# A change to a kernel

A Trainium2 kernel in raw Bass. Each change is traced through the code before it is run; then its result is given, and at the end why.

## The inputs

From the reference program:

~~~python
D_MODEL = 1024
BATCH = 1
SEQ = 256
DEPTH = 2
CHUNK = 64
Q_BLOCK = 128
EPS = 1e-6
N_EVEN = (DEPTH + 1) // 2
N_ODD = DEPTH // 2
A_HEADS = 8
A_NOPE = 64
A_ROPE = 32
A_V = 64
A_Q_LORA = 256
A_KV_LORA = 128
A_THETA = 10000.0
B_HEADS = 8
B_DH = 64
B_LEFT_CHUNKS = 8
B_BAND = B_LEFT_CHUNKS + 1
B_REL_CLIP = 128
EVEN_IN = A_Q_LORA + A_KV_LORA + A_ROPE + 3 * B_HEADS * B_DH
EVEN_MIX = A_HEADS * A_V + B_HEADS * B_DH
C_HEADS = 8
C_DH = 64
C_ROPE = C_DH // 4
ROPE_THETA = 500000.0
C_MIX = C_HEADS * 2 * C_DH
FF_DENSE = 2752
N_EXPERTS = 8
TOP_K = 2
FF_EXPERT = 3584
kernel_name = 'hybrid_mla_band_diffattn_moe_trunk'
_drawn_inputs = setup_inputs
def setup_inputs(seed: int = 0) -> dict:
    key = jax.random.key(seed)
    ks = iter(jax.random.split(key, 40))
    nrm = lambda shape, scale: jax.random.normal(next(ks), shape, jnp.float32) * scale
    gain = lambda shape: 1.0 + nrm(shape, 0.1)
    d = D_MODEL
    x = nrm((BATCH, SEQ, d), 1.0)
    positions = (jax.random.randint(next(ks), (BATCH, 1), 0, 8192, dtype=jnp.int32)
                 + jnp.arange(SEQ, dtype=jnp.int32)[None, :])
    return {
        'x': x,
        'positions': positions,
        'ev_norm_mix': gain((N_EVEN, d)),
        'ev_w_in': nrm((N_EVEN, d, EVEN_IN), d ** -0.5),
        'ev_g_cq': gain((N_EVEN, A_Q_LORA)),
        'ev_g_ckv': gain((N_EVEN, A_KV_LORA)),
        'ev_w_uq': nrm((N_EVEN, A_Q_LORA, A_HEADS, A_NOPE + A_ROPE), A_Q_LORA ** -0.5),
        'ev_w_ukv': nrm((N_EVEN, A_KV_LORA, A_HEADS, A_NOPE + A_V), A_KV_LORA ** -0.5),
        'ev_a_qnorm': gain((N_EVEN, A_NOPE + A_ROPE)),
        'ev_a_knorm': gain((N_EVEN, A_NOPE + A_ROPE)),
        'ev_b_qnorm': gain((N_EVEN, B_DH)),
        'ev_b_knorm': gain((N_EVEN, B_DH)),
        'ev_b_rel_bias': nrm((N_EVEN, B_HEADS, 2 * B_REL_CLIP + 1), 0.5),
        'ev_w_out': nrm((N_EVEN, EVEN_MIX, d), EVEN_MIX ** -0.5),
        'ev_norm_ff': gain((N_EVEN, d)),
        'ev_ff_gate': nrm((N_EVEN, d, FF_DENSE), d ** -0.5),
        'ev_ff_up': nrm((N_EVEN, d, FF_DENSE), d ** -0.5),
        'ev_ff_down': nrm((N_EVEN, FF_DENSE, d), FF_DENSE ** -0.5),
        'od_norm_mix': gain((N_ODD, d)),
        'od_w_qkv': nrm((N_ODD, d, 3 * C_MIX), d ** -0.5),
        'od_c_qnorm': gain((N_ODD, C_DH)),
        'od_c_knorm': gain((N_ODD, C_DH)),
        'od_lam_q1': nrm((N_ODD, C_DH), 0.1),
        'od_lam_k1': nrm((N_ODD, C_DH), 0.1),
        'od_lam_q2': nrm((N_ODD, C_DH), 0.1),
        'od_lam_k2': nrm((N_ODD, C_DH), 0.1),
        'od_c_subnorm': gain((N_ODD, 2 * C_DH)),
        'od_w_out': nrm((N_ODD, C_MIX, d), C_MIX ** -0.5),
        'od_norm_ff': gain((N_ODD, d)),
        'od_router': nrm((N_ODD, d, N_EXPERTS), d ** -0.5),
        'od_ex_gate': nrm((N_ODD, N_EXPERTS, d, FF_EXPERT), d ** -0.5),
        'od_ex_up': nrm((N_ODD, N_EXPERTS, d, FF_EXPERT), d ** -0.5),
        'od_ex_down': nrm((N_ODD, N_EXPERTS, FF_EXPERT, d), FF_EXPERT ** -0.5),
    }
def setup_inputs(seed=0):
    import zlib
    import numpy as np
    out = dict(_drawn_inputs(seed))
    spreads = {}
    factors = {'od_lam_k1': 8.0, 'od_lam_k2': 6.587}
    for name, (base, spread) in spreads.items():
        noise = np.random.default_rng([zlib.crc32(name.encode()), seed]).standard_normal(out[name].shape)
        drawn = base * np.exp(spread * noise) if base else spread * noise
        out[name] = __import__('jax').numpy.asarray(drawn.astype(out[name].dtype))
    for name, factor in factors.items():
        out[name] = (out[name] * factor).astype(out[name].dtype)
    return out
~~~

## The kernel

This version passes the check below. Parts that the changes do not touch are left out, as marked.

~~~python
import math
from contextlib import ExitStack
import numpy as np
import concourse.bass as bass
from concourse import mybir
F32 = mybir.dt.float32
F32R = mybir.dt.float32r
I32 = mybir.dt.int32
ALU = mybir.AluOpType
ACT = mybir.ActivationFunctionType
AX = mybir.AxisListType
P = 128
D = 1024
T = 256
TT = T // P
DC = D // P
CHUNK = 64
EPS = 1e-6
NEG = -1e30
A_HEADS, A_NOPE, A_ROPE, A_V, A_QL, A_KVL = 8, 64, 32, 64, 256, 128
A_QK = A_NOPE + A_ROPE
B_HEADS, B_DH, B_CLIP = 8, 64, 128
EVEN_IN = A_QL + A_KVL + A_ROPE + 3 * B_HEADS * B_DH
O_CKV = A_QL
O_KR = O_CKV + A_KVL
O_BQ = O_KR + A_ROPE
O_BK = O_BQ + B_HEADS * B_DH
O_BV = O_BK + B_HEADS * B_DH
C_HEADS, C_DH, C_ROPE = 8, 64, 16
C_MIX = C_HEADS * 2 * C_DH
# ... lines 31 to 34 left out
N = 512
RAW = 7
SPLIT = 3
UNIT = 2048
FCH = -(-FF // N)
FK = -(-FF // P)
ECH = FE // N
# ... lines 42 to 48 left out
G_AQ, G_AK, G_BQ, G_BK, G_CQ, G_CK, G_SUB = 35, 36, 37, 38, 39, 40, 41
G_ROWS = 42
# ... lines 51 to 83 left out
STREAM = weight_stream()
DENSE = len(STREAM)
EXPERT = expert_stream()
AT = {item: n for n, item in enumerate(STREAM)}
NARROW = 4
# ... lines 89 to 95 left out
    found = [m for m in range(max(0, n - RAW - NARROW), n) if raw_of(m) == raw_of(n)]
# ... lines 97 to 113 left out
def trunk(nc, w, out):
    with ExitStack() as ctx:
        ctx.enter_context(nc.allow_non_contiguous_dma(reason="short gain, position and router loads"))
        def sb(name, shape, dt=F32):
            return ctx.enter_context(nc.sbuf_tensor(name, shape, dt))
        def sem(name):
            return ctx.enter_context(nc.semaphore(name))
# ... lines 121 to 124 left out
        xT_hi = sb("xT_hi", [P, DC, T], F32R)
        xT_lo = sb("xT_lo", [P, DC, T], F32R)
        hT_hi = sb("hT_hi", [P, 4, T], F32R)
        hT_lo = sb("hT_lo", [P, 4, T], F32R)
        xs = sb("xs", [P, TT, D])
        ident = sb("ident", [P, P])
# ... lines 131 to 133 left out
        mask = sb("mask", [P, 384])
# ... lines 135 to 138 left out
        gcol = sb("gcol", [P, G_ROWS])
# ... lines 140 to 154 left out
        rs = sb("rs", [P, 80])
        negmax = sb("negmax", [P, 2 * C_HEADS, TT])
        psum_l = sb("psum_l", [P, 2 * C_HEADS, TT])
        rinv = sb("rinv", [P, 2 * C_HEADS, TT])
# ... lines 159 to 165 left out
        WORK = 13760
        with ExitStack() as dense_stage:
            work = dense_stage.enter_context(nc.sbuf_tensor("work", [P, WORK], F32))
# ... lines 169 to 179 left out
        def carve(base, at, *dims):
            n = math.prod(dims)
            assert at + n <= base.shape[1]
            v = base[:, at:at + n]
            names = "abc"[:len(dims)]
            if len(dims) == 1:
                return v
            return v.rearrange(f"p ({' '.join(names)}) -> p {' '.join(names)}",
                               **{k: d for k, d in zip(names[1:], dims[1:])})
        tail = raw[:, NARROW:RAW, :].rearrange("p a b -> p (a b)")
        u0 = carve(work, 0, TT, EVEN_IN)
        qa = carve(work, 3904, TT, A_HEADS * A_QK)
        kva = carve(work, 5440, TT, A_HEADS * (A_NOPE + A_V))
        ka = carve(work, 7488, TT, A_HEADS * A_QK)
        bias = carve(work, 9024, B_HEADS, T)
        S0 = 7
# ... lines 196 to 202 stand in the diff
        sq_b = carve(work, 11072, TT, 2 * B_HEADS * B_DH)
        sqa = carve(work, 11072, TT * A_HEADS, A_QK)
        sqk = carve(work, 11072 + 1536, TT, A_HEADS, A_NOPE)
# ... lines 206 to 213 left out
        u1 = carve(work, 0, TT, 3 * C_MIX)
# ... lines 215 to 219 left out
        pt1 = carve(work, C_MIX, 2, 384)
# ... lines 221 to 223 left out
        ps = ctx.enter_context(nc.psum_tensor("ps", [P, 8, N], F32))
# ... lines 225 to 240 left out
        unit_used = sem("unit_used")
# ... lines 242 to 248 left out
        rel_extended = sem("rel_extended")
        rel_stored = sem("rel_stored")
        bias_landed = sem("bias_landed")
# ... lines 252 to 271 left out
        proj_act = [sem("proj_act0"), sem("proj_act1")]
        proj_vec = [sem("proj_vec0"), sem("proj_vec1")]
        u_squared = sem("u_squared")
        u_sums = sem("u_sums")
        u_roots = sem("u_roots")
# ... lines 277 to 280 left out
        up_vec = sem("up_vec")
# ... lines 282 to 284 left out
        qk_normed = sem("qk_normed")
        qk_psum = sem("qk_psum")
        q_turned = sem("q_turned")
        k_turned = sem("k_turned")
        scores_psum = sem("scores_psum")
        max_ready = sem("max_ready")
        exp_done = sem("exp_done")
# ... lines 292 to 298 stand in the diff
        yT_psum = sem("yT_psum")
        yT_hi = sem("yT_hi")
        yT_ready = sem("yT_ready")
# ... lines 302 to 336 left out
        y_lo_ready = sem("y_lo_ready")
        y_psum = sem("y_psum")
# ... lines 339 to 345 stand in the diff
        def side(j):
            return slice(j % 2 * P, (j % 2 + 1) * P)
# ... lines 348 to 357 stand in the diff
        assert FF - (FCH - 1) * N <= 2 * P
        n_gains = 16
        n_rows = 9
        IN_J = -(-EVEN_IN // N)
# ... lines 362 to 364 left out
        def blocks(bank, n=4):
            return ps[:, bank, 0:n * P].rearrange("p (a b) -> p a b", b=P)
# ... lines 367 to 476 left out
        def _(act):
            chain = [0]
            def link(ins):
                chain[0] += 1
                ins.then_inc(act_chain, 1)
                act.wait_ge(act_chain, chain[0])
# ... lines 483 to 525 left out
            def norm_roots(k):
                act.wait_ge(act_chain, chain[0])
                act.activation(root[:, 2 * k:2 * k + TT], ssq[:, 2 * k:2 * k + TT], ACT.Sqrt,
                               scale=1.0 / D, bias=eps[:, 0:1]).then_inc(root_ready, 1)
            def project(kind, layer, u, total, chunks):
                for j in chunks:
                    a, m = cols(j, total)
                    n = AT[kind, j, 1]
                    split_to(n + SPLIT + 1 if kind != "in" else min(n + SPLIT + 1, AT["out0", 0, 0]))
                    if j == 0:
                        act.wait_ge(rstd_ready, 2 * layer + 1)
# ... lines 537 to 561 stand in the diff
            load_root_table()
            norm_part(0, 0)
# ... lines 564 to 588 left out
            for t in range(TT):
                for m, (a, n) in enumerate(((0, 512), (512, 256))):
                    act.activation(qa[:, t, a:a + n], ps[:, 2 * t + m, 0:n], ACT.Copy).then_inc(up_act, 1)
# ... lines 592 to 595 left out
            act.activation(sqk, kva.rearrange("p t (g d) -> p t g d", d=A_NOPE + A_V)[:, :, :, 0:A_NOPE],
                           ACT.Square).then_inc(a_squared, 1)
            split_to(AT["in", UP_AFTER, 0] + SPLIT + 1)
# ... lines 599 to 604 stand in the diff
            act.activation(sq_b, u0[:, :, O_BQ:O_BV], ACT.Square).then_inc(u_squared, 1)
            act.wait_ge(u_sums, 2)
            act.activation(rs[:, 48:80], ss[:, 48:80], ACT.Sqrt, scale=1.0 / B_DH, bias=eps[:, 0:1]).then_inc(u_roots, 1)
            project("in", 0, u0, EVEN_IN, range(UP_AFTER + 1, IN_J))
# ... lines 609 to 616 stand in the diff
            for i in range(A_HEADS + B_HEADS + TURN_LAG):
                if i in (4, 7, 10):
# ... lines 619 to 628 stand in the diff
            norm_square(1, 0)
            norm_part(6, 1)
# ... lines 631 to 635 left out
            for j in range(FCH + 1):
                for t in range(TT):
                    if j < FCH:
                        split_to(AT["gate", j, t] + SPLIT + 1)
                    if j >= 1:
                        m = cols(j - 1, FF)[1]
                        whole, s = m // P, TT * (j - 1) + t
                        bank = LAST_BANK if j == FCH and t == 1 else 3
# ... lines 644 to 668 left out
            for m in range(2):
                project("qkv", 1, u1, 3 * C_MIX, range(2 * m, 2 * m + 2))
                act.wait_ge(proj_vec[1], 2 * m + 2)
                act.wait_ge(proj_act[1], 2 * m + 2)
# ... lines 673 to 675 left out
                act.activation(part_groups(rs, m), part_groups(ss, m), ACT.Sqrt, scale=1.0 / C_DH, bias=eps[:, 0:1]).then_inc(u_roots, 1)
            project("qkv", 1, u1, 3 * C_MIX, range(4, QKV_J))
            for t in range(TT):
# ... lines 679 to 685 stand in the diff
                act.activation(half_heads(rs, half), half_heads(ss, half), ACT.Sqrt, scale=1.0 / (2 * C_DH), bias=eps[:, 0:1]).then_inc(o_roots, 1)
            for i in range(C_HEADS + TURN_LAG):
                if i < C_HEADS:
                    for m in range(2):
                        exponentials(2 * i + m, A_HEADS + B_HEADS + 2 * i + m, s1, (2 * i + m) % S1)
                if i == C_HEADS:
                    load_root_table()
# ... lines 693 to 704 stand in the diff
                act.wait_ge(landed[r], i * (16 * len(EXPERT) // RAW) + 16 * (DENSE_LANDINGS[r] + q // RAW + 1))
                act.wait_ge(unit_used, i * len(EXPERT) + DENSE + q - SPLIT + 1)
                act.activation(w_hi[:, (DENSE + q) % SPLIT, :], raw[:, r, :], ACT.Copy).then_inc(hi_ready, 1)
            def gathered_hi(p, half):
                act.wait_ge(gather_psum, 4 * p + 2 * half + 1)
                bank = GATHER_BANK[2 * half]
                act.activation(xT_hi[:, 4 * half:4 * half + 4, :], ps[:, bank:bank + 2, :].rearrange("p b (c n) -> p (b c) n", n=T),
                               ACT.Copy).then_inc(x_hi_ready, 1)
            def gathered_lo(p, half):
                act.wait_ge(gather_psum, 4 * p + 2 * half + 2)
                bank = GATHER_BANK[2 * half + 1]
# ... lines 716 to 812 left out
        def _(dve):
            chain = [0]
            def link(ins):
                chain[0] += 1
                ins.then_inc(vec_chain, 1)
                dve.wait_ge(vec_chain, chain[0])
# ... lines 819 to 885 left out
            def copy_out(kind, layer, u, total, j):
# ... lines 887 to 889 left out
                dve.wait_ge(unit_used, AT[kind, j, 1] + 1)
                dve.tensor_scalar(u[:, 1, a:a + m], ps[:, 5 + 2 * (j % 2), 0:m], rstd[:, 4 * layer + 1:4 * layer + 2], None,
                                  ALU.mult).then_inc(proj_vec[layer], 1)
            def rotate(x1, x2, cos, sin, tmp):
                dve.tensor_tensor(tmp[0], x1, cos, ALU.mult)
                dve.tensor_tensor(tmp[1], x2, sin, ALU.mult)
                dve.tensor_tensor(tmp[2], x2, cos, ALU.mult)
# ... lines 897 to 929 stand in the diff
            norm_scale(0, G_MIX0, 0, 0)
# ... lines 931 to 959 left out
            for part in (TURN_2, TURN_3):
                link(dve.scalar_tensor_tensor(out=trig[:, :, :, :], in0=turns[:, :, :, :], scalar=-part,
# ... lines 962 to 971 stand in the diff
                ins = dve.tensor_tensor(lamv[:, 2 * m, :], lamv[:, 2 * m, :], lamv[:, 2 * m + 1, :], ALU.mult)
# ... lines 973 to 986 left out
            for t in range(TT):
                dve.tensor_scalar(u0[:, t, 0:O_CKV], u0[:, t, 0:O_CKV], rs[:, t:t + 1], None, ALU.mult)
                dve.tensor_scalar(u0[:, t, O_CKV:O_KR], u0[:, t, O_CKV:O_KR], rs[:, 2 + t:3 + t], None, ALU.mult).then_inc(c_normed, 1)
# ... lines 990 to 992 left out
            for t in range(TT):
                dve.wait_ge(c_psum, t + 1)
                scale(4 + t, t, 3, G_C)
# ... lines 996 to 1005 stand in the diff
                    dve.tensor_copy(kva[:, t, m * N:(m + 1) * N], ps[:, 4 + 2 * t + m, :]).then_inc(up_vec, 1)
            split_to(AT["ukv", 0, 0] + SPLIT + 1)
            dve.wait_ge(a_squared, 1)
            dve.tensor_reduce(ss[:, 0:16], sqa[:, :, 0:A_NOPE], AX.X, ALU.add)
            dve.tensor_reduce(ss[:, 16:32].rearrange("p (t g) -> p t g", t=TT), sqk, AX.X, ALU.add)
            dve.tensor_reduce(ss[:, 32:48], sqa[:, :, A_NOPE:A_QK], AX.X, ALU.add).then_inc(a_sums, 1)
# ... lines 1012 to 1036 left out
            dve.tensor_copy(kh[:, :, :, A_NOPE:A_QK], kr.unsqueeze(2).to_broadcast([P, TT, A_HEADS, A_ROPE])).then_inc(qk_normed, 1)
            dve.wait_ge(u_squared, 2)
# ... lines 1039 to 1063 stand in the diff
            out0 = AT["out0", 0, 0]
            for u in range(A_HEADS + B_HEADS):
                if u in (6, 9, 12):
                    split_to(out0 + u // 3 - 1)
# ... lines 1068 to 1084 stand in the diff
            for j in range(FCH + 1):
                for t in range(TT):
                    if j < FCH:
                        split_to(AT["gate", j, t] + SPLIT + 1)
                    if j >= 1:
                        m = cols(j - 1, FF)[1]
                        whole, s = m // P, TT * (j - 1) + t
                        bank = LAST_BANK if j == FCH and t == 1 else 3
# ... lines 1093 to 1148 left out
            for i in range(C_HEADS + DIFF_LAG):
# ... lines 1150 to 1153 left out
                if i == C_HEADS // 2:
                    split_to(AT["out1", 0, 0] + 2)
# ... lines 1156 to 1162 stand in the diff
                dve.wait_ge(o_squared, half + 1)
                dve.tensor_reduce(half_heads(ss, half), squares, AX.X, ALU.add).then_inc(o_sums, 1)
                dve.wait_ge(o_roots, half + 1)
                link(dve.reciprocal(half_heads(rs, half), half_heads(rs, half)))
                r = half_heads(rs, half)
# ... lines 1168 to 1178 stand in the diff
                k = (DENSE + q) % SPLIT
                dve.tensor_tensor(w_lo[:, k, :], raw[:, raw_of(DENSE + q), :], w_hi[:, k, :].bitcast(F32),
                                  ALU.subtract).then_inc(lo_ready, 1)
# ... lines 1182 to 1365 left out
        def _(pe):
            def split(n):
                pe.wait_ge(lo_ready, n + 1)
                k = {"uq": 2, "ukv": 1, "out0": 2, "out1": 2, "down": 2}.get(STREAM[n][0], 4)
                m = pieces(n)[0][2] if len(pieces(n)) == 1 else 2 * D
                return [x[:, n % SPLIT, 0:m].rearrange("p (k n) -> p k n", k=k) for x in (w_hi, w_lo)]
            def product(out, x_hi, x_lo, hi, lo, start, stop):
                pe.matmul(out, x_hi, hi, start=start, stop=False)
                pe.matmul(out, x_hi, lo, start=False, stop=False)
                return pe.matmul(out, x_lo, hi, start=False, stop=stop)
# ... lines 1376 to 1385 left out
            def last_unit(stage, k, rows, x_hi, x_lo, hi, lo, stop):
                for f in range(4):
                    t, half = quarter(f)
                    tok, col = slice(t * P, (t + 1) * P), slice(half * N, (half + 1) * N)
                    for c, r in enumerate(rows):
                        ins = product(ps[:, 4 + TT * t + half, :], x_hi[0:r, c, tok], x_lo[0:r, c, tok], hi[0:r, c, col], lo[0:r, c, col],
                                      False, c == len(rows) - 1)
                    ins.then_inc(out_psum if f < 3 else unit_used, 1)
                    if f == 2:
                        norm_turn(k, 0)
                for f in range(1, 4):
                    norm_turn(k, f)
# ... lines 1398 to 1409 left out
            def project(layer, kind, total, k, chunks):
                for j in chunks:
                    m = cols(j, total)[1]
                    for u in range(2):
# ... lines 1414 to 1417 left out
                        for t in range(TT):
# ... lines 1419 to 1424 left out
                            tok = slice(t * P, (t + 1) * P)
# ... lines 1426 to 1438 left out
            def turn_heads(f, src, rows):
                if f % 12 >= 4:
                    pe.wait_ge(k_turned if f % 2 else q_turned, f // 2 - 1)
                for n in range(4):
# ... lines 1443 to 1500 stand in the diff
                        for n in range(4):
                            t, nn = divmod(n, 2)
                            tok, col = slice(t * P, (t + 1) * P), slice(nn * N, (nn + 1) * N)
                            ins = product(ps[:, 4 + n, :], xT_hi[:, k, tok], xT_lo[:, k, tok], hi[:, c, col], lo[:, c, col],
                                          k == 0, False)
                    ins.then_inc(unit_used, 1)
# ... lines 1507 to 1525 left out
            hi, lo = split(AT["ukv", 0, 0])
# ... lines 1527 to 1532 left out
            ins.then_inc(unit_used, 1)
            project(0, "in", EVEN_IN, 0, range(UP_AFTER, IN_J))
            pe.wait_ge(qk_normed, 1)
            for t in range(TT):
                for half in range(2):
# ... lines 1538 to 1569 stand in the diff
                for n in range(-(-m // P)):
# ... lines 1571 to 1573 left out
            for j in range(FCH + 1):
                for part, kind in enumerate(("gate", "up")):
                    for u in range(2):
                        if j < FCH:
                            m = cols(j, FF)[1]
                            hi, lo = split(AT[kind, j, u])
# ... lines 1580 to 1624 left out
            pe.wait_ge(q_turned, 10)
            pe.wait_ge(k_turned, 10)
            for i in range(C_HEADS + VALUE_LAG):
                if i < C_HEADS:
                    for m in range(2):
                        r = slice(m * C_DH, (m + 1) * C_DH)
                        scores(16 + 2 * i + m, lambda t: qtc[r, i, t * P:(t + 1) * P], lambda n: ktc[r, i, 0:n])
# ... lines 1632 to 1642 stand in the diff
                pe.wait_ge(hT_copied, f + 1)
                for c in range(4 * half, 4 * half + 4):
# ... lines 1645 to 1652 left out
            def gather(r, bank, width):
                part, half = (xg_hi, xg_lo)[r % 2], r // 2
                each = N // width
                for c in range(4):
                    at = slice(c % each * width, (c % each + 1) * width)
# ... lines 1658 to 1770 left out
        def _(pool):
            pool.wait_ge(rel_extended, 1)
            pool.dma_start(rel_scratch, rel[:, :]).then_inc(rel_stored, 16)
            pool.wait_ge(rel_stored, 16)
# ... lines 1775 to 1780 stand in the diff
        'ev_a_qnorm', 'ev_a_knorm', 'ev_b_qnorm', 'ev_b_knorm', 'ev_b_rel_bias', 'ev_w_out',
# ... lines 1782 to 1800 left out
~~~

## The check

Each version is built for the chip and then run in the instruction-level simulator with its race detector on. The run must end, and the outputs must be finite and agree with the reference within bounds. A version can fail by a data race, a semaphore race, a deadlock, NaN or inf, wrong values, a read of memory that it has not written, or a refusal by the build. The simulator fills memory that was never written with NaN and refuses most reads of bytes that still belong to an earlier tile.

## Change 1, to the kernel above

~~~diff
--- before.py
+++ after.py
@@ -196,7 +196,7 @@
         s0 = carve(work, 11072, S0, 384)
         qta, kta = carve(tail, 0, A_HEADS, T), carve(tail, 2048, A_HEADS, T)
         qtb, ktb = carve(tail, 4096, B_HEADS // 2, T), carve(tail, 5120, B_HEADS // 2, T)
-        pt0 = carve(work, 7488, 2, 384)
+        pt0 = carve(work, 7488, 4, 384)
         bias_rev = carve(tail, 0, B_HEADS, T)
         rel = carve(work, 5440, 384)[0:B_HEADS, :]
         sq_c = carve(work, 11072, TT, O_BQ)
@@ -292,7 +292,9 @@
         diff_done = sem("diff_done")
         p_psum = sem("p_psum")
         p_turned = sem("p_turned")
-        p_turned_mla = sem("p_turned_mla")
+        p_normed = sem("p_normed")
+        bias_scaled = sem("bias_scaled")
+        bias_masked = sem("bias_masked")
         pv_done = sem("pv_done")
         outputs_ready = sem("outputs_ready")
         y_ready = sem("y_ready")
@@ -339,7 +341,9 @@
         scatter_psum = sem("scatter_psum")
         scatter_read = sem("scatter_read")
         stored = sem("stored")
-        SCORE_BANKS = (0, 1, 6)
+        SCORE_BANKS = ((0, 1, 6) * 4 + (1, 6, 1, 6), (0, 1, 6) * 5 + (0,))
+        TURNED_BANK = (4, 5, 4, 0)
+        PAIRS_0 = (A_HEADS + B_HEADS) // 2
         DIFF_LAG, TURN_LAG, VALUE_LAG = 2, 3, 5
         def part_groups(x, m):
             return x[:, 0:TT * 2 * C_GROUPS].rearrange("p (t g) -> p t g", t=TT)[:, :, m * C_GROUPS:(m + 1) * C_GROUPS]
@@ -348,10 +352,14 @@
         def half_heads(x, half):
             return x[:, 0:TT * C_HEADS].rearrange("p (t g) -> p t g", t=TT)[:, :, half * C_HEADS // 2:(half + 1) * C_HEADS // 2]
         def score_bank(unit):
-            return SCORE_BANKS[unit % len(SCORE_BANKS)]
-        def output_bank(layer, n):
-            per, width = (2, 2 * C_DH) if layer else (4, A_V)
-            return 4 + n // per % 2, [t * per * width + n % per * width for t in range(TT)]
+            return SCORE_BANKS[unit // 16][unit % 16]
+        def score_before(unit):
+            found = [v for v in range(unit // 16 * 16, unit) if score_bank(v) == score_bank(unit)]
+            return found[-1] if found else None
+        def output_bank(n):
+            return 4 + n // 2 % 2, [t * 4 * C_DH + n % 2 * 2 * C_DH for t in range(TT)]
+        def turned_outputs(u):
+            return ps[:, TURNED_BANK[u], :].rearrange("p (a b) -> p a b", b=T)
         GATHER_BANK = (2, 0, 2, 0)
         FIRST_BANK = (2, 0, 4, 2)
         LAST_BANK = (4 * (FCH - 1) + 1) % 3
@@ -537,25 +545,33 @@
                     act.wait_ge(unit_used, n + 1)
                     act.activation(u[:, 0, a:a + m], ps[:, 4 + 2 * (j % 2), 0:m], ACT.Copy,
                                    scale=rstd[:, 4 * layer:4 * layer + 1]).then_inc(proj_act[layer], 1)
-            def turn_q(f, dst, rows, col):
+            def scale_bias():
+                act.wait_ge(bias_landed, 16 * B_HEADS)
+                last = bias_rev[:, 0, T - 1:T]
+                keys_first = bass.AP(last.tensor, last.offset, [[last.ap[0][0], P], [T, B_HEADS], [-1, T]])
+                act.activation(bias[:, :, :], keys_first, ACT.Copy, scale=B_DH ** 0.5).then_inc(bias_scaled, 1)
+            def turn_q(f, dst, rows, col, bank=None):
                 act.wait_ge(qk_psum, f + 1)
-                act.activation(dst, blocks(f % 4)[0:rows], ACT.Copy, scale=gcol[0:rows, col:col + 1]).then_inc(q_turned, 1)
+                act.activation(dst, blocks(f % 4 if bank is None else bank)[0:rows], ACT.Copy, scale=gcol[0:rows, col:col + 1]).then_inc(q_turned, 1)
             def exponentials(u, unit, s, slot):
                 act.wait_ge(max_ready, unit + 1)
                 act.activation(s[:, slot, 0:P], s[:, slot, 0:P], ACT.Exp, scale=-1.0,
                                bias=negmax[:, u, 0:1], accum_out=psum_l[:, u, 0:1])
                 act.activation(s[:, slot, P:384], s[:, slot, P:384], ACT.Exp, scale=-1.0,
                                bias=negmax[:, u, 1:2], accum_out=psum_l[:, u, 1:2]).then_inc(exp_done, 1)
-            def turn_p(head, pt):
+            def turn_p(head, pt, slots):
                 act.wait_ge(p_psum, head + 1)
-                if head >= 2:
-                    act.wait_ge(pv_done, head - 1)
-                act.activation(pt[:, head % 2, :], ps[:, 2 + head % 2, 0:384], ACT.Copy).then_inc(p_turned, 1)
-            def turn_y(layer, half):
+                if head >= slots:
+                    act.wait_ge(pv_done, head - slots + 1)
+                act.activation(pt[:, head % slots, :], ps[:, 2 + head % 2, 0:384], ACT.Copy).then_inc(p_turned, 1)
+            def heads_hi(u):
+                act.wait_ge(pv_done, 4 * u + 4)
+                act.activation(xT_hi[:, 2 * u:2 * u + 2, :], turned_outputs(u), ACT.Copy).then_inc(yT_hi, 1)
+            def turn_y(half):
                 for t in range(TT):
                     f = 2 * half + t
-                    act.wait_ge(yT_psum, 4 * layer + f + 1)
-                    scale = 1.0 if layer == 0 else gcol[:, G_SUB:G_SUB + 1]
+                    act.wait_ge(yT_psum, f + 1)
+                    scale = gcol[:, G_SUB:G_SUB + 1]
                     act.activation(xT_hi[:, 4 * half:4 * half + 4, t * P:(t + 1) * P], blocks(f), ACT.Copy,
                                    scale=scale).then_inc(yT_hi, 1)
             act.wait_ge(consts_ready, 1)
@@ -599,6 +615,7 @@
             act.wait_ge(a_sums, 1)
             act.activation(rs[:, 0:32], ss[:, 0:32], ACT.Sqrt, scale=1.0 / A_NOPE, bias=eps[:, 0:1])
             act.activation(rs[:, 32:48], ss[:, 32:48], ACT.Sqrt, scale=1.0 / A_ROPE, bias=eps[:, 0:1]).then_inc(a_roots, 1)
+            scale_bias()
             project("in", 0, u0, EVEN_IN, [UP_AFTER])
             act.wait_ge(proj_vec[0], UP_AFTER + 1)
             act.wait_ge(proj_act[0], UP_AFTER + 1)
@@ -609,8 +626,6 @@
             for t in range(TT):
                 for half in range(2):
                     turn_q(4 * t + 2 * half, qta[0:A_QK, 4 * half:4 * half + 4, t * P:(t + 1) * P], A_QK, G_AQ)
-            for t in range(TT):
-                turn_q(8 + 2 * t, qtb[:, :, t * P:(t + 1) * P], P, G_BQ)
             act.wait_ge(lam_sums, 1)
             act.activation(lams[:, 2:4], lams[:, 0:2], ACT.Exp).then_inc(lam_exps, 1)
             out0 = AT["out0", 0, 0]
@@ -619,10 +634,14 @@
                     split_to(out0 + i // 3)
                 if i < A_HEADS + B_HEADS:
                     exponentials(i, i, s0, i % S0)
-                if i >= A_HEADS + TURN_LAG:
-                    turn_p(i - TURN_LAG, pt0)
-            turn_y(0, 0)
-            turn_y(0, 1)
+                if i in (2, 3):
+                    t = i - 2
+                    turn_q(8 + 2 * t, qtb[:, :, t * P:(t + 1) * P], P, G_BQ, 4)
+                if i >= TURN_LAG:
+                    turn_p(i - TURN_LAG, pt0, 4)
+                if i in (8, 12, 16):
+                    heads_hi(i // 4 - 2)
+            heads_hi(3)
             split_to(WIDE_FROM + SPLIT - 1)
             load_root_table()
             norm_part(6, 0)
@@ -679,7 +698,7 @@
                 for half in range(2):
                     turn_q(12 + 4 * t + 2 * half, qtc[:, 4 * half:4 * half + 4, t * P:(t + 1) * P], P, G_CQ)
             def square_outputs(half):
-                act.wait_ge(outputs_ready, 4 + 2 * half + 2)
+                act.wait_ge(outputs_ready, 2 * half + 2)
                 act.activation(sqo[:, :, half * N:(half + 1) * N], xs[:, :, half * N:(half + 1) * N], ACT.Square).then_inc(o_squared, 1)
             def output_roots(half):
                 act.wait_ge(o_sums, half + 1)
@@ -693,12 +712,12 @@
                 if i == C_HEADS + 1:
                     square_outputs(0)
                 if i >= TURN_LAG:
-                    turn_p(A_HEADS + B_HEADS + i - TURN_LAG, pt1)
+                    turn_p(A_HEADS + B_HEADS + i - TURN_LAG, pt1, 2)
             output_roots(0)
-            turn_y(1, 0)
+            turn_y(0)
             square_outputs(1)
             output_roots(1)
-            turn_y(1, 1)
+            turn_y(1)
             split_to(DENSE)
             def split_unit(i, q):
                 r = raw_of(DENSE + q)
@@ -897,33 +916,35 @@
                 link(dve.tensor_tensor(tmp[3], x1, sin, ALU.mult))
                 dve.tensor_tensor(x1, tmp[0], tmp[1], ALU.subtract)
                 link(dve.tensor_tensor(x2, tmp[2], tmp[3], ALU.add))
-            def turn_k(f, dst, rows, col):
+            def turn_k(f, dst, rows, col, bank=None):
                 dve.wait_ge(qk_psum, f + 1)
-                dve.tensor_scalar(dst, blocks(f % 4)[0:rows], gcol[0:rows, col:col + 1], None, ALU.mult).then_inc(k_turned, 1)
+                dve.tensor_scalar(dst, blocks(f % 4 if bank is None else bank)[0:rows], gcol[0:rows, col:col + 1], None, ALU.mult).then_inc(k_turned, 1)
             def scores(u, unit, s, slot, factor, added, slot_head):
                 dve.wait_ge(scores_psum, unit + 1)
                 if slot_head is not None:
                     dve.wait_ge(p_psum, slot_head + 1)
                 for t, (a, n) in enumerate(((0, P), (P, T))):
-                    ins = dve.tensor_tensor_reduce(out=s[:, slot, a:a + n], in0=ps[:, score_bank(unit % 16), a:a + n], in1=added[t],
+                    ins = dve.tensor_tensor_reduce(out=s[:, slot, a:a + n], in0=ps[:, score_bank(unit), a:a + n], in1=added[t],
                                                    scale=-factor, scalar=3e38, op0=ALU.add, op1=ALU.min, accum_out=negmax[:, u, t:t + 1])
                 ins.then_inc(max_ready, 1)
-            def turn_p(head, pt):
-                dve.wait_ge(p_psum, head + 1)
-                if head >= 2:
-                    dve.wait_ge(pv_done, head - 1)
-                dve.tensor_copy(pt[:, head % 2, :], ps[:, 2 + head % 2, 0:384]).then_inc(p_turned_mla, 1)
-            def low_y(layer, half):
+            def normalize(head):
+                dve.wait_ge(exp_done, head + 1)
+                link(dve.reciprocal(rinv[:, head, :], psum_l[:, head, :]))
+                for t, (a, n) in enumerate(((0, P), (P, T))):
+                    p = s0[:, head % S0, a:a + n]
+                    ins = dve.tensor_scalar(p, p, rinv[:, head, t:t + 1], None, ALU.mult)
+                ins.then_inc(p_normed, 1)
+            def heads_lo(u):
+                dve.wait_ge(yT_hi, u + 1)
+                dve.tensor_tensor(xT_lo[:, 2 * u:2 * u + 2, :], turned_outputs(u), xT_hi[:, 2 * u:2 * u + 2, :].bitcast(F32),
+                                  ALU.subtract).then_inc(yT_ready, 1)
+            def low_y(half):
                 for t in range(TT):
                     f = 2 * half + t
                     v = (slice(None), slice(4 * half, 4 * half + 4), slice(t * P, (t + 1) * P))
-                    dve.wait_ge(yT_hi, 4 * layer + f + 1)
-                    if layer == 0:
-                        ins = dve.tensor_tensor(xT_lo[v], blocks(f), xT_hi[v].bitcast(F32), ALU.subtract)
-                    else:
-                        ins = dve.scalar_tensor_tensor(out=xT_lo[v], in0=blocks(f), scalar=gcol[:, G_SUB:G_SUB + 1],
-                                                       in1=xT_hi[v].bitcast(F32), op0=ALU.mult, op1=ALU.subtract)
-                    ins.then_inc(yT_ready, 1)
+                    dve.wait_ge(yT_hi, 4 + f + 1)
+                    dve.scalar_tensor_tensor(out=xT_lo[v], in0=blocks(f), scalar=gcol[:, G_SUB:G_SUB + 1],
+                                             in1=xT_hi[v].bitcast(F32), op0=ALU.mult, op1=ALU.subtract).then_inc(yT_ready, 1)
             dve.wait_ge(mix_turned, 1)
             dve.tensor_copy(gcol[:, 0:DC], ps[:, 7, 0:DC]).then_inc(mix_ready, 1)
             dve.wait_ge(mix_ready, 1)
@@ -962,10 +983,6 @@
                                               in1=trig[:, :, :, :], op0=ALU.mult, op1=ALU.add))
             link(dve.tensor_scalar(trig[:, 1, :, :], trig[:, 1, :, :], math.pi / 2, None, ALU.add))
             dve.tensor_scalar(turns[:, :, :, :], trig[:, :, :, :], PI_BELOW, -PI_BELOW, ALU.min, ALU.max).then_inc(angles_ready, 1)
-            st = bias_rev.ap[0][0]
-            def reversed_keys(head, first, n):
-                last = bias_rev[:, head, T - 1 - first:T - first]
-                return bass.AP(last.tensor, last.offset, [[st, P], [-1, n]])
             split_to(SPLIT)
             dve.wait_ge(rows_landed, 16 * n_rows)
             for m in range(2):
@@ -996,10 +1013,6 @@
             for t in range(TT):
                 low_part(4 + t, cT(hT_lo, t), cT(hT_hi, t), 3).then_inc(c_ready, 1)
             project("in", 0, u0, EVEN_IN, range(1, UP_AFTER))
-            dve.wait_ge(bias_landed, 16 * B_HEADS)
-            for head in range(B_HEADS):
-                dve.scalar_tensor_tensor(out=bias[:, head, :], in0=reversed_keys(head, 0, T), scalar=B_DH ** 0.5, in1=mask[:, P:384],
-                                         op0=ALU.mult, op1=ALU.add)
             dve.wait_ge(unit_used, AT["ukv", 0, 0] + 1)
             for t in range(TT):
                 for m in range(2):
@@ -1039,25 +1052,22 @@
             dve.tensor_reduce(ss[:, 48:80].rearrange("p (t g) -> p t g", t=TT),
                               sq_b.rearrange("p t (g d) -> p t g d", d=B_DH), AX.X, ALU.add).then_inc(u_sums, 1)
             turn_mla_keys(0)
-            dve.wait_ge(u_roots, 2)
-            link(dve.reciprocal(rs[:, 48:80], rs[:, 48:80]))
-            for t in range(TT):
-                heads = u0[:, t, O_BQ:O_BV].rearrange("p (g d) -> p g d", d=B_DH)
-                ins = dve.tensor_tensor(heads, heads, rs[:, 48 + 16 * t:64 + 16 * t].unsqueeze(2).to_broadcast([P, 16, B_DH]), ALU.mult)
-            ins.then_inc(qk_normed, 1)
             turn_mla_keys(1)
             project("in", 0, u0, EVEN_IN, range(UP_AFTER + 1, IN_J))
-            for t in range(TT):
-                turn_k(8 + 2 * t + 1, ktb[:, :, t * P:(t + 1) * P], P, G_BK)
-            def head_outputs(layer, g):
-                per, width, step = (2, 2 * C_DH, 2) if layer else (4, A_V, 1)
+            def normalize_band():
+                dve.wait_ge(u_roots, 2)
+                link(dve.reciprocal(rs[:, 48:80], rs[:, 48:80]))
+                for t in range(TT):
+                    heads = u0[:, t, O_BQ:O_BV].rearrange("p (g d) -> p g d", d=B_DH)
+                    ins = dve.tensor_tensor(heads, heads, rs[:, 48 + 16 * t:64 + 16 * t].unsqueeze(2).to_broadcast([P, 16, B_DH]), ALU.mult)
+                ins.then_inc(qk_normed, 1)
+            def head_outputs(g):
+                per, width = 2, 2 * C_DH
                 first = g * per
-                dve.wait_ge(pv_done, 16 * layer + first + per)
-                if not layer:
-                    link(dve.reciprocal(rinv[:, first:first + per, :], psum_l[:, first:first + per, :]))
+                dve.wait_ge(pv_done, 16 + first + per)
                 n = per * width
-                r = rinv[:, first * step:(first + per) * step, :].rearrange("p (k s) t -> p s t k", s=step)[:, 0]
-                bank = output_bank(layer, first)[0]
+                r = rinv[:, first * 2:(first + per) * 2, :].rearrange("p (k s) t -> p s t k", s=2)[:, 0]
+                bank = output_bank(first)[0]
                 dve.tensor_tensor(xs[:, :, g * n:(g + 1) * n].rearrange("p t (k d) -> p t k d", d=width),
                                   ps[:, bank, 0:TT * n].rearrange("p (t k d) -> p t k d", t=TT, d=width),
                                   r.unsqueeze(3).to_broadcast([P, TT, per, width]), ALU.mult).then_inc(outputs_ready, 1)
@@ -1068,17 +1078,24 @@
                 if u < A_HEADS:
                     added, factor = (mask[:, 0:P], mask[:, P:384]), A_QK ** -0.5
                 else:
+                    if u == A_HEADS:
+                        dve.wait_ge(bias_masked, 1)
                     row = bias[:, u - A_HEADS, :]
                     added, factor = (row[:, P:T], row), B_DH ** -0.5
                 scores(u, u, s0, u % S0, factor, added, u - S0 if u >= S0 else None)
-                if TURN_LAG <= u < A_HEADS + TURN_LAG:
-                    turn_p(u - TURN_LAG, pt0)
-                if u in (10, 14):
-                    head_outputs(0, (u - 10) // 4)
-            for g in (2, 3):
-                head_outputs(0, g)
-            low_y(0, 0)
-            low_y(0, 1)
+                if u == 1:
+                    normalize_band()
+                if u >= DIFF_LAG:
+                    normalize(u - DIFF_LAG)
+                if u in (2, 3):
+                    t = u - 2
+                    turn_k(8 + 2 * t + 1, ktb[:, :, t * P:(t + 1) * P], P, G_BK, 5)
+                if u in (9, 13):
+                    heads_lo(u // 4 - 2)
+            for head in range(A_HEADS + B_HEADS - DIFF_LAG, A_HEADS + B_HEADS):
+                normalize(head)
+            heads_lo(2)
+            heads_lo(3)
             split_to(WIDE_FROM + 1)
             add_and_norm(0, AT["out0", 0, DC // 2 - 1], 1, G_FF0, 6)
             split_to(WIDE_FROM + SPLIT)
@@ -1156,7 +1173,7 @@
                 if i >= DIFF_LAG:
                     difference(i - DIFF_LAG)
                 if i in (7, 9):
-                    head_outputs(1, (i - 7) // 2)
+                    head_outputs((i - 7) // 2)
             def output_norm(half):
                 heads = xs[:, :, half * N:(half + 1) * N].rearrange("p t (g d) -> p t g d", d=2 * C_DH)
                 squares = sqo[:, :, half * N:(half + 1) * N].rearrange("p t (g d) -> p t g d", d=2 * C_DH)
@@ -1168,11 +1185,11 @@
                 dve.tensor_tensor(heads, heads, r.unsqueeze(3).to_broadcast([P, TT, C_HEADS // 2, 2 * C_DH]), ALU.mult).then_inc(y_ready, 1)
             output_norm(0)
             for g in (2, 3):
-                head_outputs(1, g)
-            low_y(1, 0)
+                head_outputs(g)
+            low_y(0)
             split_to(AT["out1", 0, 0] + 3)
             output_norm(1)
-            low_y(1, 1)
+            low_y(1)
             split_to(DENSE)
             def split_unit(i, q):
                 dve.wait_ge(hi_ready, i * len(EXPERT) + DENSE + q + 1)
@@ -1443,58 +1460,90 @@
                     ins = pe.transpose(ps[0:rows, f % 4, n * P:(n + 1) * P], src(n), ident[:, :])
                 ins.then_inc(qk_psum, 1)
             def scores(unit, q, k):
-                if unit % 16 >= len(SCORE_BANKS):
-                    pe.wait_ge(max_ready, unit - len(SCORE_BANKS) + 1)
-                b = score_bank(unit % 16)
+                if score_before(unit) is not None:
+                    pe.wait_ge(max_ready, score_before(unit) + 1)
+                b = score_bank(unit)
                 pe.matmul(ps[:, b, 0:P], q(0), k(P), start=True, stop=True)
                 pe.matmul(ps[:, b, P:384], q(1), k(T), start=True, stop=True).then_inc(scores_psum, 1)
-            def keep_busy(count):
+            def band_scores(first):
+                pe.wait_ge(max_ready, score_before(first + 1) + 1)
+                pair = (first - A_HEADS) // 2
+                for t, (a, n) in enumerate(((0, P), (P, T))):
+                    for m in range(2):
+                        r = slice(m * B_DH, (m + 1) * B_DH)
+                        ins = pe.matmul(ps[:, score_bank(first + m), a:a + n], qtb[r, pair, t * P:(t + 1) * P], ktb[r, pair, 0:n],
+                                        start=True, stop=True)
+                        if t == 1:
+                            ins.then_inc(scores_psum, 1)
+            def keep_busy(count, x):
                 for n in range(count):
-                    pe.matmul(ps[:, 7, :], xT_hi[:, n, 0:P], xT_hi[:, 0:2, :].rearrange("p c n -> p (c n)"), start=True, stop=True)
-            def wait_turned(head):
-                if head < A_HEADS:
-                    pe.wait_ge(p_turned_mla, head + 1)
-                else:
-                    pe.wait_ge(p_turned, head - A_HEADS + 1)
+                    pe.matmul(ps[:, 7, :], x[:, n, 0:P], x[:, 0:2, :].rearrange("p c n -> p (c n)"), start=True, stop=True)
             def turn_p(head, ready, count, s, slot):
                 pe.wait_ge(ready, count)
                 if head >= 2:
-                    wait_turned(head - 2)
+                    pe.wait_ge(p_turned, head - 1)
                 for n in range(3):
                     ins = pe.transpose(ps[:, 2 + head % 2, n * P:(n + 1) * P], s[:, slot, n * P:(n + 1) * P], ident[:, :])
                 ins.then_inc(p_psum, 1)
-            def weigh_values(layer, n, pt, v, width):
-                head = 16 * layer + n
-                bank, at = output_bank(layer, n)
-                per = 2 if layer else 4
-                wait_turned(head)
-                if n % per == 0 and n >= 2 * per:
-                    pe.wait_ge(outputs_ready, 4 * layer + n // per - 1)
+            def values_turned(c, v):
+                u = c // 2
+                pe.wait_ge(p_turned, 2 * c + 2)
+                if c == 0:
+                    pe.wait_ge(q_turned, 6)
+                if c == 2:
+                    pe.wait_ge(k_turned, 6)
+                if c == 4:
+                    pe.wait_ge(yT_ready, 1)
+                if c == 6:
+                    pe.wait_ge(max_ready, 10)
+                a = c % 2 * T
+                for t in range(TT):
+                    for m in range(2):
+                        p = pt0[:, (2 * c + m) % 4, :]
+                        rows = slice(m * A_V, (m + 1) * A_V)
+                        if t == 0:
+                            pe.matmul(ps[rows, TURNED_BANK[u], a:a + T], v(2 * c + m, 0), p[:, 0:T], start=True, stop=False)
+                        else:
+                            pe.matmul(ps[rows, TURNED_BANK[u], a + P:a + T], v(2 * c + m, 1), p[:, T:384], start=False, stop=True).then_inc(pv_done, 1)
+            def weigh_values(n, pt, v, width):
+                head = 16 + n
+                bank, at = output_bank(n)
+                pe.wait_ge(p_turned, head + 1)
+                if n % 2 == 0 and n >= 4:
+                    pe.wait_ge(outputs_ready, n // 2 - 1)
                 p = pt[:, head % 2, :]
                 out0, out1 = (ps[:, bank, a:a + width] for a in at)
                 pe.matmul(out0, p[:, 0:P], v(0), start=True, stop=True)
                 pe.matmul(out1, p[:, P:2 * P], v(0), start=True, stop=False)
                 pe.matmul(out1, p[:, 2 * P:384], v(1), start=False, stop=True).then_inc(pv_done, 1)
-            def out_projection(layer):
+            def heads_chunk(k):
+                u, c = divmod(k, 2)
+                if c == 0:
+                    pe.wait_ge(yT_ready, max(u + 1, 3))
+                hi, lo = split(AT["out0", 0, u])
+                for n in range(4):
+                    t, nn = divmod(n, 2)
+                    tok, col = slice(t * P, (t + 1) * P), slice(nn * N, (nn + 1) * N)
+                    ins = product(ps[:, 4 + n, :], xT_hi[:, k, tok], xT_lo[:, k, tok], hi[:, c, col], lo[:, c, col], k == 0, False)
+                if c:
+                    ins.then_inc(unit_used, 1)
+            def out_projection():
                 def turn(half):
-                    if layer:
-                        pe.wait_ge(y_ready, half + 1)
-                    else:
-                        pe.wait_ge(outputs_ready, 2 * half + 2)
+                    pe.wait_ge(y_ready, half + 1)
                     for t in range(TT):
                         for n in range(4):
                             c = 4 * half + n
                             ins = pe.transpose(ps[:, 2 * half + t, n * P:(n + 1) * P], xs[:, t, c * P:(c + 1) * P], ident[:, :])
                         ins.then_inc(yT_psum, 1)
                 turn(0)
-                pe.wait_ge(outputs_ready, 4 * layer + 4)
+                pe.wait_ge(outputs_ready, 4)
                 for u in range(DC // 2):
                     if u == 1:
                         turn(1)
-                    pe.wait_ge(yT_ready, 4 * layer + 2 * (u // 2) + 2)
-                    hi, lo = split(AT[f"out{layer}", 0, u])
+                    pe.wait_ge(yT_ready, 4 + 2 * (u // 2) + 2)
+                    hi, lo = split(AT["out1", 0, u])
                     if u == DC // 2 - 1:
-                        last_unit(2 * layer, 2 * layer + 1, (P, P), xT_hi[:, 2 * u:2 * u + 2, :], xT_lo[:, 2 * u:2 * u + 2, :], hi, lo, True)
+                        last_unit(2, 3, (P, P), xT_hi[:, 2 * u:2 * u + 2, :], xT_lo[:, 2 * u:2 * u + 2, :], hi, lo, True)
                         break
                     for c in range(2):
                         k = 2 * u + c
@@ -1538,32 +1587,55 @@
                     for m, src in enumerate((qa, ka)):
                         turn_heads(4 * t + 2 * half + m,
                                    lambda n: src[:, t, (4 * half + n) * A_QK:(4 * half + n + 1) * A_QK], A_QK)
-            pe.wait_ge(qk_normed, 2)
-            for t in range(TT):
+            def turn_band(t):
+                if t:
+                    pe.wait_ge(q_turned, 5)
+                    pe.wait_ge(k_turned, 5)
                 for m, first in enumerate((O_BQ, O_BK)):
-                    turn_heads(8 + 2 * t + m, lambda n: u0[:, t, first + n * P:first + (n + 1) * P], P)
-            pe.wait_ge(q_turned, 6)
-            pe.wait_ge(k_turned, 6)
-            heads = A_HEADS + B_HEADS
-            for i in range(heads + VALUE_LAG):
-                if i < A_HEADS:
-                    scores(i, lambda t: qta[0:A_QK, i, t * P:(t + 1) * P], lambda n: kta[0:A_QK, i, 0:n])
-                elif i < heads:
-                    pair, m = divmod(i - A_HEADS, 2)
-                    r = slice(m * B_DH, (m + 1) * B_DH)
-                    scores(i, lambda t: qtb[r, pair, t * P:(t + 1) * P], lambda n: ktb[r, pair, 0:n])
-                if TURN_LAG <= i < heads + TURN_LAG:
-                    n = i - TURN_LAG
-                    turn_p(n, exp_done, n + 1, s0, n % S0)
-                keep_busy(2)
-                if i >= VALUE_LAG:
-                    n = i - VALUE_LAG
-                    if n < A_HEADS:
-                        weigh_values(0, n, pt0, lambda t: kva[:, t, n * P + A_NOPE:(n + 1) * P], A_V)
-                    else:
-                        c = O_BV + (n - A_HEADS) * B_DH
-                        weigh_values(0, n, pt0, lambda t: u0[:, t, c:c + B_DH], B_DH)
-            out_projection(0)
+                    for n in range(4):
+                        ins = pe.transpose(ps[:, 4 + m, n * P:(n + 1) * P], u0[:, t, first + n * P:first + (n + 1) * P], ident[:, :])
+                    ins.then_inc(qk_psum, 1)
+            def value(head, t):
+                if head < A_HEADS:
+                    return kva[:, t, head * P + A_NOPE:(head + 1) * P]
+                a = O_BV + (head - A_HEADS) * B_DH
+                return u0[:, t, a:a + B_DH]
+            pe.wait_ge(q_turned, 4)
+            pe.wait_ge(k_turned, 4)
+            pe.wait_ge(proj_act[0], IN_J)
+            for i in range(PAIRS_0 + 2):
+                if i < A_HEADS // 2:
+                    for head in (2 * i, 2 * i + 1):
+                        scores(head, lambda t: qta[0:A_QK, head, t * P:(t + 1) * P], lambda n: kta[0:A_QK, head, 0:n])
+                elif i < PAIRS_0:
+                    if i == A_HEADS // 2:
+                        pe.wait_ge(q_turned, 6)
+                        pe.wait_ge(k_turned, 6)
+                    band_scores(2 * i)
+                if i == 2:
+                    turn_band(1)
+                for head in (2 * i - 3, 2 * i - 2):
+                    if 0 <= head < A_HEADS + B_HEADS:
+                        turn_p(head, p_normed, head + 1, s0, head % S0)
+                if i == 1:
+                    pe.wait_ge(qk_normed, 2)
+                    turn_band(0)
+                if i == 2:
+                    pe.wait_ge(proj_vec[0], IN_J)
+                if i == PAIRS_0:
+                    values_turned(i - 2, value)
+                    heads_chunk(0)
+                elif i > PAIRS_0:
+                    heads_chunk(1)
+                    values_turned(i - 2, value)
+                elif i >= 2:
+                    keep_busy(2, hT_hi)
+                    values_turned(i - 2, value)
+            for k in range(2, DC - 2):
+                heads_chunk(k)
+            pe.wait_ge(yT_ready, 4)
+            hi, lo = split(AT["out0", 0, DC // 2 - 1])
+            last_unit(0, 1, (P, P), xT_hi[:, DC - 2:DC, :], xT_lo[:, DC - 2:DC, :], hi, lo, True)
             def turn_hidden(j, t, bank):
                 m = cols(j, FF)[1]
                 pe.wait_ge(ff_prod, TT * j + t + 1)
@@ -1632,11 +1704,11 @@
                 if TURN_LAG <= i < C_HEADS + TURN_LAG:
                     n = i - TURN_LAG
                     turn_p(16 + n, diff_done, n + 1, s1, 2 * n % S1)
-                keep_busy(2)
+                keep_busy(2, xT_hi)
                 if i >= VALUE_LAG:
                     n = i - VALUE_LAG
-                    weigh_values(1, n, pt1, lambda t: u1[:, t, 2 * C_MIX + n * P:2 * C_MIX + (n + 1) * P], 2 * C_DH)
-            out_projection(1)
+                    weigh_values(n, pt1, lambda t: u1[:, t, 2 * C_MIX + n * P:2 * C_MIX + (n + 1) * P], 2 * C_DH)
+            out_projection()
             pe.wait_ge(router_ready, 1)
             for f in range(4):
                 t, half = quarter(f)
@@ -1775,6 +1847,8 @@
             for head in range(B_HEADS):
                 shifted = bass.AP(rel_scratch.tensor, head * 384 + 1, [[1, P], [1, T]])
                 pool.dma_start(bias_rev[:, head, :], shifted).then_inc(bias_landed, 16)
+            pool.wait_ge(bias_scaled, 1)
+            pool.memset(bias[0:CHUNK, :, T - CHUNK:T], NEG).then_inc(bias_masked, 1)
             pool.wait_ge(unit_used, AT["out1", 0, 0] + 1)
             pool.dma_start(gain_ff[:, :], w["od_norm_ff"][0].partition_broadcast(P)).then_inc(gain_ff_landed, 16)
 _INS = ['x', 'positions', 'ev_norm_mix', 'ev_w_in', 'ev_g_cq', 'ev_g_ckv', 'ev_w_uq', 'ev_w_ukv',
~~~

### Trace

1. The hunks in order.
 - `pt0` grows from 2 to 4 slots at `work` 7488.
 - Semaphores: `p_turned_mla` goes; `p_normed`, `bias_scaled` and `bias_masked` come.
 - `SCORE_BANKS` becomes a table per layer; `TURNED_BANK` and `PAIRS_0` are new; `output_bank` serves layer 1 only.
 - ACT: adds `scale_bias` (reads `bias_rev`, writes `bias`), banked `turn_q`, `turn_p` with slots, and `heads_hi`; `turn_y` and `outputs_ready` lose their layer-0 counts.
 - DVE: adds `normalize` and `heads_lo`; `normalize_band` moves into the loop. The bias block with `dve.wait_ge(bias_landed, 16 * B_HEADS)` is removed.
 - PE: adds `band_scores`, `values_turned`, `heads_chunk`, `turn_band` and a new pair loop.
 - Pool: memset of part of `bias`.

2. Space. `pt0` is 4*384 = 1536 words, 7488 to 9024, exactly `ka`. ACT writes it after `p_psum`, which PE increments behind its transposes of `ka`. The Trainium skill's TensorE page has matmuls complete in program order. Closed.

3. Score banks. Units 0..11 use 0,1,6 in turn; 12..15 use 1,6,1,6. `score_before(3)` = 0, so `max_ready` 1. `band_scores(8)` uses banks 6 and 0, whose predecessors are 5 and 6; it waits for 7. `band_scores(12)` uses 1 and 6, predecessors 10 and 11, waits for 12. `band_scores(14)` waits for 14. Its two heads use different row halves but different banks, so the row-tile clash on one bank does not arise. Unit 9 is the last on bank 0, and `values_turned(6)` waits `max_ready` 10. Closed.

4. Values. `p[:, 0:T]` holds keys 0..127 for queries 0..255; `p[:, T:384]` holds keys 128..255 for queries 128..255, landing in columns a+128..a+256. `start=True` for m=0 clears bits on partitions 0..63, for m=1 on 64..127, so the groups stay separate. Chunk 1's start clears bits of the bank, not chunk 0's finished data. Features come out as 128c + 64m + d, the head order that `out0` expects. Bank 4 is reused at c=4 behind `yT_ready` 1. Closed.

5. Could the engines lock up?
 - First trips: PE i=1 issues scores 2 and 3, then `turn_p(0)` on `p_normed` 1. DVE gives it at u=2, after `normalize_band` at u=1. `turn_band(0)` then gives `qk_psum` 10, which DVE wants at u=2; ACT wants 9 at i=2.
 - PE i=2: `turn_band(1)` waits turned counts 5, both available, and `qk_psum` 12 frees DVE at u=3.
 - Middle: PE i=5 needs `p_turned` 8, given by ACT at i=10 on `max_ready` 11. DVE u=10 has `scores_psum` 12 available from `band_scores(10)`. `heads_lo(0)` at u=9 waits `heads_hi(0)`, which needs `pv_done` 4 from PE i=3.
 - Last: `heads_chunk(0)` waits `yT_ready` 3, given after `normalize(15)`, whose `exp_done` 16 needs unit 15. `heads_hi(2)` needs `pv_done` 12 from c=5. c=7 needs `p_turned` 16, where ACT waits `pv_done` 12. No cycle.

6. Projection banks. Scores start after only `proj_act[0]` reaches IN_J = 4. Does `turn_band(0)` overwrite bank 5 while DVE still copies j=2? It waits `qk_normed` 2, which DVE issues behind all its projections. `keep_busy` on bank 7 comes after the `proj_vec` wait. `heads_chunk` on bank 6 is behind `yT_ready` 3, which DVE issues after `scores(15)`. Closed.

7. Counts. `yT_hi` and `yT_ready` reach 4 in layer 0; layer 1 waits 4+f+1 on `yT_hi`. `p_turned` is 16 after layer 0, and layer 1 waits head+1 from 17. `outputs_ready` and `yT_psum` now count layer 1 only and their printed waits agree. `s0` slot u%7 is rewritten behind `p_psum` u-6, the transpose of head u-7.

8. Bias values. `keys_first` starts at column 255 and steps -1 per head, the old reversal, times 8. Pool writes NEG to partitions 0..63, columns 192..255. For the first token tile `row[:, P:T]` puts that on keys 64..127; for the second, on keys 192..255. That is a chunk mask of 64. The lines filling `mask` are left out, so equality with the old mask is not printed. DVE reads after `bias_masked`, itself after `bias_scaled`. ACT reads `bias_rev` before it writes `qta` over it. GpSimd writes SBUF only, legal.

9. The removed block took a wait with it. What else did `dve.wait_ge(bias_landed, 16 * B_HEADS)` protect? `rel = carve(work, 5440, 384)[0:B_HEADS, :]` and `kva = carve(work, 5440, ...)` start at the same word. Pool does `pool.dma_start(rel_scratch, rel[:, :]).then_inc(rel_stored, 16)`, waits `rel_stored`, and only then issues the DMAs that increment `bias_landed`. So the old DVE wait implied that the read of `rel` had ended.

10. The new DVE order is `project("in", ..., range(1, UP_AFTER))`, `dve.wait_ge(unit_used, AT["ukv", 0, 0] + 1)`, then `dve.tensor_copy(kva[:, t, m * N:(m + 1) * N], ...)`. For t=0, m=0 this writes words 5440..5951 on all partitions, over `rel`'s 5440..5823 on partitions 0..7. `unit_used` comes from PE's weight use, and no printed line carries `rel_stored` to PE.

11. Does the moved wait on ACT reach DVE in time? `scale_bias()` stands after `act.wait_ge(a_sums, 1)`; `a_sums` is incremented by DVE after the `kva` copies and the reductions. So ACT's wait on `bias_landed` follows the write and cannot order it. `bias_masked` is later still. `rel_extended` comes before the DMA and shows only that it may begin. The DMA's read of `rel` and the DVE's write of `kva` are thus unordered on the printed lines. The Trainium skill's DMA page gives the completion semaphore as the ordering an author has. Some DVE, PE and sync lines are left out; a wait on `rel_stored` there would order it, but none is printed.

12. Remaining places. `normalize` links the reciprocal before using it as a scalar, as the Trainium skill's VectorE page requires for a same-engine read. `normalize_band` waits `u_roots` 2, behind ACT's squares of `u0`. `keep_busy(2, hT_hi)` reads chunks 0 and 1, within the parts the latent turn filled.

13. The forecast. Counts, banks and slot reuse close. The fault is the lost order between pool's DMA read of `rel` and DVE's write of `kva` at word 5440. It has no dependence on data and comes before the attention loop. The expected result is a data race report; a hidden wait is the main way to a pass.

Verdict before the run: it fails with a data race (chance of passing: 19 in 100).

### Result

The version failed with a data race.

~~~text
RaceCondition: Single-core race (core 0)
WRITE(work) without proper synchronization with prior op READ(work) that updates rel_stored to 16, but this WRITE only waited on rel_stored >= 0. The prior op is SDMA packets on SWDGE queue 0 (qPoolDynamic) engines 0,1,2,3,4,5,6,7 (#0 on engine 0).
Prior Instruction I-14487 :  PL DMACopy wait:S[rel_extended]>=1 out=[dt.float32@rel_scratch_set:[[384, 8], [1, 384]]] in=[dt.float32@work_set+5440:[[13760, 8], [1, 384]]] queue=qPoolDynamic mode=Copy oob_is_err=True cce_op=AluOpType.bypass single_packet=False ant_dge_precooked=False  update:S[rel_stored]+=16
Current Instruction I-3776 : DVE TensorCopy wait:S[unit_used]>=6 out=[dt.float32@work_set+5440:[[13760, 128], [1, 512]]] in=[dt.float32@ps_set+2048:[[4096, 128], [1, 512]]]  update:S[up_vec]++1
  F
~~~

## Trying a fix

Steps 9 to 11 found this fault: I-14487 is pool's read of `rel` at `work` 5440, I-3776 the DVE copy into `kva` there, waiting only for `unit_used` 6. DVE must wait `rel_stored` 16 before that copy; ACT's later `bias_landed` wait cannot supply it.

~~~diff
--- before.py
+++ after.py
@@ -1014,4 +1014,5 @@
                 low_part(4 + t, cT(hT_lo, t), cT(hT_hi, t), 3).then_inc(c_ready, 1)
             project("in", 0, u0, EVEN_IN, range(1, UP_AFTER))
+            dve.wait_ge(rel_stored, 16)
             dve.wait_ge(unit_used, AT["ukv", 0, 0] + 1)
             for t in range(TT):
~~~

The full count of 16 arrives only once pool's DMA has finished, so every `kva` copy follows the read of `rel`. The wait stands where the removed, stronger one stood, and pool gives its event without needing the copies, so no new cycle is expected. No count or space changes. The remaining risk is a second fault behind the first: bank handovers in the new pair loop, or a hidden earlier use of `bias`. Chance of passing: 85 in 100.

The patched version passed the check.

The run confirms that the one wait closes the race; the patched version was not run on a chip. The wait asks for the DMA that reads `rel` alone, its write to `rel_scratch` included, less than the removed wait on `bias_landed`. The line that increments `rel_extended`, for which pool waits first, is left out, so that the new wait closes no cycle is shown by the run and not by the printed code. It gives up the overlap of pool's DMA with the `kva` copies and the DVE work behind them. No other printed place needs the same mending.

## Why change 1 failed

An engine's write over words that a DMA reads must be ordered after that read has ended; a wait on the DMA's full completion count, or a chain of waits that begins with one, gives that order. The rule comes from the message, and the DMA page of the Trainium skill likewise makes the full completion semaphore the author's ordering. Before the change, the DVE wait on `bias_landed` gave that order through pool's own earlier wait.

On a chip the same unordered pair could send `kva` values into `rel_scratch`, and so into the bias; whether the timing ever allows it is not run.

The trace in hindsight. The forecast was right. Steps 9 to 11 decided it and hold, naming the buffer, word, DMA and first DVE copy of the message. Recounted: score predecessors of units 9, 13 and 15 are 6, 11 and 13, giving waits of 7, 12 and 14; 7488 + 1536 = 9024. Step 8 left mask equality open on left-out lines, and step 11 allowed for an unseen wait on `rel_stored`. The message removes the second doubt. The patched version's pass settles the first within the bounds of the check, and shows no other fault there from the bank, count and lock-up questions of steps 2 to 7.

To carry over. When a block that moves to another engine takes a semaphore wait with it, list every buffer that wait protected through the producer's own earlier waits, including aliases carved at the same offset that the block never names.
